# A change to a kernel

A Trainium2 kernel in raw Bass. Each change is traced through the code before it is run; then its result is given, and at the end why.

## The inputs

From the reference program:

~~~python
D_MODEL = 1024
BATCH = 1
SEQ = 256
DEPTH = 2
POOL_WINDOWS = (2, 4, 8, 16)
N_POOL_GROUPS = len(POOL_WINDOWS)
POOL_WIDTH = D_MODEL // 2
POOL_GROUP = POOL_WIDTH // N_POOL_GROUPS
POOL_OUT_GROUP = D_MODEL // N_POOL_GROUPS
ATTN_HEADS = 8
HEAD_DIM = 64
ATTN_WIDTH = ATTN_HEADS * HEAD_DIM
MOBA_BLOCK = 256
MOBA_TOPK = 3
Q_CHUNK = 16
N_BRANCHES = 2
IN_WIDTH = POOL_WIDTH + 3 * ATTN_WIDTH + N_BRANCHES * D_MODEL
PEER_HEADS = 8
PEER_NKEYS = 128
PEER_EXPERTS = PEER_NKEYS * PEER_NKEYS
PEER_QDIM = 256
PEER_HALF = PEER_QDIM // 2
PEER_TOPK = 16
TOKEN_CHUNK = 128
EPS = 1e-6
kernel_name = "hybrid_pool_moba_peer_trunk"
_drawn_inputs = setup_inputs
def setup_inputs(seed: int = 0) -> dict:
    key = jax.random.key(seed)
    ks = jax.random.split(key, 14)
    f = jnp.float32
    nrm = lambda k_, shape, s: jax.random.normal(k_, shape, f) * s
    return {
        "x": nrm(ks[0], (BATCH, SEQ, D_MODEL), 1.0),
        "mix_norm": 1.0 + nrm(ks[1], (DEPTH, D_MODEL), 0.02),
        "w_in": nrm(ks[2], (DEPTH, D_MODEL, IN_WIDTH), D_MODEL ** -0.5),
        "w_pool": nrm(ks[3], (DEPTH, N_POOL_GROUPS, POOL_GROUP, POOL_OUT_GROUP), POOL_GROUP ** -0.5),
        "pool_scale": 1.0 + nrm(ks[4], (DEPTH, D_MODEL), 0.02),
        "w_attn_up": nrm(ks[5], (DEPTH, ATTN_WIDTH, D_MODEL), ATTN_WIDTH ** -0.5),
        "w_out": nrm(ks[6], (DEPTH, D_MODEL, D_MODEL), D_MODEL ** -0.5),
        "ffn_norm": 1.0 + nrm(ks[7], (DEPTH, D_MODEL), 0.02),
        "peer_wq": nrm(ks[8], (DEPTH, D_MODEL, PEER_HEADS * PEER_QDIM), D_MODEL ** -0.5),
        "peer_keys": nrm(ks[9], (DEPTH, 2, PEER_NKEYS, PEER_HALF), PEER_HALF ** -0.5),
        "peer_u": nrm(ks[10], (DEPTH, PEER_EXPERTS, D_MODEL), D_MODEL ** -0.5),
        "peer_v": nrm(ks[11], (DEPTH, PEER_EXPERTS, D_MODEL), PEER_HEADS ** -0.5),
        "final_norm": 1.0 + nrm(ks[12], (D_MODEL,), 0.02),
    }
def setup_inputs(seed=0):
    import zlib
    import numpy as np
    out = dict(_drawn_inputs(seed))
    spreads = {}
    factors = {}
    for name, (base, spread) in spreads.items():
        noise = np.random.default_rng([zlib.crc32(name.encode()), seed]).standard_normal(out[name].shape)
        drawn = base * np.exp(spread * noise) if base else spread * noise
        out[name] = __import__('jax').numpy.asarray(drawn.astype(out[name].dtype))
    for name, factor in factors.items():
        out[name] = (out[name] * factor).astype(out[name].dtype)
    return out
~~~

## The kernel

This version passes the check below. Parts that the changes do not touch are left out, as marked.

~~~python
from contextlib import ExitStack
import numpy as np
import concourse.bass as bass
from concourse import mybir
F32 = mybir.dt.float32
U32 = mybir.dt.uint32
ALU = mybir.AluOpType
ACT = mybir.ActivationFunctionType
AX = mybir.AxisListType
P = 128
S = 256
NT = S // P
D = 1024
KC = D // P
HEADS, DH = 8, 64
WINDOWS = (2, 4, 8, 16)
NG = len(WINDOWS)
GOUT = D // NG
AW = HEADS * DH
NA = AW // P
PH, NK, TOPK = 8, 128, 16
NHP = 2 * PH
HK = PH * TOPK
EXPERTS = NK * NK
EPS = 1e-6
LOWEST = -3.0e38
MASKED = -1.0e30
BANK = 512
CW = 256
UPW = 512
IN_CHUNKS = (4 * AW + 2 * D) // CW
UP_CHUNKS = D // UPW
OUT_CHUNKS = D // CW
PQ_CHUNKS = PH * 2 * P // CW
C_P, C_Q, C_K, C_V = (i * AW // CW for i in range(4))
C_GATE = 4 * AW // CW
C_UP = IN_CHUNKS
C_OUT = C_UP + UP_CHUNKS
C_PQ = C_OUT + OUT_CHUNKS
CHUNKS = C_PQ + PQ_CHUNKS
W_SLOTS = 4
HEAD_PAIRS = [(hd, hd + 2) for hd in range(HEADS) if hd % 4 < 2]
RING = 16
HALF = RING // 2
TRIPS = HK // RING
A_HEAD = 1 + 2
A_P, A_Q, A_K, A_V, A_POOL = (A_HEAD + i for i in range(1, 6))
A_GATES = A_POOL + 2 * D // BANK
A_SOFT = A_GATES + HEADS // 2
A_O = A_SOFT + 1
A_MERGED = A_O + 2
A_H2 = A_MERGED + 2
A_PQ = [A_H2 + n for n in (1, 2, 4, 6)]
A_SCORE = [A_H2 + n for n in (3, 5, 7, 8)]
A_ALL = A_SCORE[-1]
C_ID = 0
C_IOTA = C_ID + P
C_DIST = C_IOTA + TOPK
C_BAND = C_DIST + NT * S
C_BASE = C_BAND + NT * NG * NT * P
# ... lines 61 to 76 left out
def build(nc, consts, x, mix_norm, w_in, w_pool, pool_scale, w_attn_up, w_out, ffn_norm, peer_wq,
# ... lines 78 to 81 left out
    with ExitStack() as ctx:
        def sb(name, shape, dt=F32):
            return ctx.enter_context(nc.sbuf_tensor(name, shape, dt))
        sems = []
        def sem(name):
            s = ctx.enter_context(nc.semaphore(name))
            sems.append(s)
            return s
        cst = sb("cst", [P, C_BASE + windows])
        ident = cst[:, C_ID:C_ID + P]
        iota16 = cst[:, C_IOTA:C_IOTA + TOPK]
        xs = sb("xs", [P, NT * D])
        hn = sb("hn", [P, D])
        hT = sb("hT", [P, KC, P])
        gains = sb("gains", [2 * KC, P])
# ... lines 97 to 100 left out
        keys = sb("keys", [P, 2, P])
# ... lines 102 to 113 left out
        sv = sb("sv", [P, NHP, TOPK])
        si = sb("si", [P, NHP, TOPK], U32)
        sif = sb("sif", [P, NHP, TOPK])
        cv = sb("cv", [P, PH, TOPK])
        ci = sb("ci", [P, HK], U32)
        cab = sb("cab", [P, 2, HK], U32)
        cabf = sb("cabf", [P, 2, HK])
        picked = sb("picked", [P, 2, HK])
        gsum = sb("gsum", [P, PH])
        base = sb("base", [P, 1])
        prob = sb("prob", [P, HK])
        expert = sb("expert", [P, HK], U32)
# ... lines 126 to 134 left out
        cand = buf3[:, :].rearrange("p (h n) -> p h n", h=PH)
        ring = sb("ring", [P, RING, D])
        tok = sb("tok", [P, D])
        prob_g = sb("prob_g", [P, HK])
        expert_g = sb("expert_g", [P, HK], U32)
        stage = sb("stage", [P, 2, HALF], U32)
        acc = sb("acc", [P, 2, D])
        dots = sb("dots", [P, HK])
        g1 = sb("g1", [P, HK])
        g2 = sb("g2", [P, HK])
        wgt = sb("wgt", [P, HK])
        abank = [ctx.enter_context(nc.psum_tensor(f"abank{i}", [P, BANK], F32)) for i in range(4)]
        vbank = [ctx.enter_context(nc.psum_tensor(f"vbank{i}", [P, BANK], F32)) for i in range(4)]
        row_landed = [ctx.enter_context(nc.semaphore(f"row_landed{i}")) for i in range(RING)]
        start_in = sem("start_in")
        cleared = sem("cleared")
        small_in = sem("small_in")
        SMALL = 6 * 16
        w_landed = [sem(f"w_landed{i}") for i in range(W_SLOTS)]
        w_used = sem("w_used")
        a_full, a_done = sem("a_full"), sem("a_done")
        v_full, v_done = sem("v_full"), sem("v_done")
# ... lines 157 to 169 left out
        handed = sem("handed")
        expert_ready = sem("expert_ready")
# ... lines 172 to 174 left out
        dve_step = sem("dve_step")
        u_step = sem("u_step")
        v_step = sem("v_step")
        staged = sem("staged")
        stage_seen = sem("stage_seen")
        x_final = sem("x_final")
        out_in = sem("out_in")
        def x_of(tile):
            return xs[:, bass.ds(tile * D, D)]
        def blocks(b):
            return b[:, :].rearrange("p (k n) -> p k n", n=P)
        def mix_sync(sp, lay):
            one = bass.ds(lay, 1)
            def chunk(c):
                if c >= W_SLOTS:
                    sp.wait_ge(w_used, c - W_SLOTS + 1)
                slot = wring[:, c % W_SLOTS, :]
                if C_UP <= c < C_OUT:
                    w, n, width = w_attn_up, c - C_UP, UPW
                else:
                    w, n = ((w_in, c) if c < C_UP else
                            (w_out, c - C_OUT) if c < C_PQ else (peer_wq, c - C_PQ))
                    width = CW
                sp.dma_start(slot.rearrange("p (k n) -> p k n", n=width),
                             w[one, :, n * width:(n + 1) * width].rearrange("l (k p) n -> p (l k) n", p=P)
                             ).then_inc(w_landed[c % W_SLOTS], 16)
            for n, g in enumerate((mix_norm, ffn_norm)):
                sp.dma_start(gains[n * KC:(n + 1) * KC, :], g[one, :].rearrange("l (k p) -> (l k) p", p=P)).then_inc(small_in, 16)
            for c in range(2):
                chunk(c)
            sp.dma_start(keys[:, :, :], peer_keys[one, :, :, :].rearrange("l a n d -> n (l a) d")).then_inc(small_in, 16)
            for c in range(2, W_SLOTS):
                chunk(c)
            sp.dma_start(wpool[:, :, :], w_pool[one, :, :, :].rearrange("l g c o -> c (l g) o")).then_inc(small_in, 16)
            sp.dma_start(gffn[:, :], ffn_norm[one, :].to_broadcast([P, D])).then_inc(small_in, 16)
            sp.dma_start(pscale[:, :], pool_scale[one, :].to_broadcast([P, D])).then_inc(small_in, 16)
            for c in range(W_SLOTS, CHUNKS):
                chunk(c)
        def mix_scalar(act, tile, copied, tanh):
            job = [0]
            def bank():
                act.wait_ge(a_full, job[0] + 1)
                return abank[job[0] % 4]
            def emptied(ins):
                ins.then_inc(a_done, 1)
                job[0] += 1
            def copy_out(dst, view=blocks, func=ACT.Copy, scale=1.0):
                emptied(act.activation(dst, view(bank()), func, scale=scale))
            def norm(n, junk):
                act.activation(junk, x_of(tile), ACT.Square, accum_out=stat[:, 0:1]).then_inc(ssq_done, 1)
                act.wait_ge(rinv_done, n + 1)
                act.activation(stat[:, 2:3], stat[:, 1:2], ACT.Sqrt).then_inc(root_done, 1)
                act.wait_ge(root_done, n + 1)
                act.activation(hn[:, :], x_of(tile), ACT.Copy, scale=stat[:, 2:3]).then_inc(hn_done, 1)
            def turned(n):
                for half in range(2):
# ... lines 231 to 235 left out
                    emptied(ins)
            copied()
            norm(0, gates[:, 0:D])
            act.wait_ge(small_in, SMALL)
            b = bank()
            act.activation(keysT[:, :, :], blocks(b)[:, 0:2, :], ACT.Copy)
            emptied(act.activation(gainT[:, :, :], b[:, 2 * P:2 * P + 2 * KC].rearrange("p (n k) -> p n k", n=2),
# ... lines 243 to 257 left out
            for hd in range(HEADS):
                act.activation(soft[:, hd, :], soft[:, hd, :], ACT.Copy,
                               scale=srec[:, hd:hd + 1]).then_inc(soft_done, 1)
            for hd in range(0, HEADS, 2):
                copy_out(softT[:, hd:hd + 2, :], lambda b: b[:, :].rearrange("p (h n) -> p h n", n=S))
# ... lines 263 to 271 left out
                    copy_out(pqT[:, 4 * n:4 * n + 4, :])
                if n >= 1:
                    copy_out(score[:, 4 * n - 4:4 * n, :])
            tanh()
            act.wait_ge(top_shift, 1)
            act.activation(prob[:, :], prob[:, :], ACT.Exp).then_inc(top_exp, 1)
        def mix_tensor(pe, tile):
            count = {"a": 0, "v": 0}
            banks = {"a": (abank, a_full, a_done), "v": (vbank, v_full, v_done)}
            def claim(kind):
                bank, _, done = banks[kind]
                n = count[kind]
                if n >= 4:
                    pe.wait_ge(done, n - 3)
                return bank[n % 4]
            def filled(kind, ins):
                ins.then_inc(banks[kind][1], 1)
                count[kind] += 1
            def turn(src, n):
                for k in range(0, n, 4):
                    b = claim("a")
                    for j in range(min(4, n - k)):
                        ins = pe.transpose(b[:, j * P:(j + 1) * P], src(k + j), ident)
                    filled("a", ins)
            def weights(c, width=CW):
                pe.wait_ge(w_landed[c % W_SLOTS], 16 * (c // W_SLOTS + 1))
                return wring[:, c % W_SLOTS, :].rearrange("p (k n) -> p k n", n=width)
            def through(c):
                pe.drain().then_inc(w_used, 1)
            def rows_by(c, kind):
                b = claim(kind)
                for m in range(BANK // CW):
                    w = weights(c + m)
                    for k in range(KC):
                        ins = pe.matmul(b[:, m * CW:(m + 1) * CW], hT[:, k, :], w[:, k, :],
                                        start=(k == 0), stop=(k == KC - 1))
                    if m == BANK // CW - 1:
                        filled(kind, ins)
                    through(c + m)
# ... lines 311 to 319 left out
                        filled("a", ins)
                    if lo + P == CW:
                        through(cc)
            pe.wait_ge(small_in, SMALL)
            b = claim("a")
            for a in range(2):
                pe.transpose(b[:, a * P:(a + 1) * P], keys[:, a, :], ident)
# ... lines 327 to 351 left out
            for c in range(C_GATE, C_UP, 2):
                rows_by(c, "a")
            pe.wait_ge(a_done, A_POOL)
            for g in range(0, NG, 2):
                b = claim("v")
                for m in range(2):
                    ins = pe.matmul(b[:, m * GOUT:(m + 1) * GOUT], mT[:, g + m, :], wpool[:, g + m, :],
# ... lines 359 to 398 left out
        def vector_side(dve):
            steps = [0]
            def step(ins):
                ins.then_inc(dve_step, 1)
                steps[0] += 1
            def settle():
                dve.wait_ge(dve_step, steps[0])
            return step, settle
        def mix_vector(dve, tile, window, step, settle):
            job = [0]
            def bank():
                dve.wait_ge(v_full, job[0] + 1)
                return vbank[job[0] % 4]
            def emptied(ins):
                ins.then_inc(v_done, 1)
                job[0] += 1
            def norm(n):
                dve.wait_ge(ssq_done, n + 1)
                step(dve.tensor_scalar(stat[:, 1:2], stat[:, 0:1], 1.0 / D, EPS, ALU.mult, ALU.add))
                settle()
                dve.reciprocal(stat[:, 1:2], stat[:, 1:2]).then_inc(rinv_done, 1)
            def first_norm():
                step(dve.tensor_copy(base[:, :], cst[:, bass.ds(window + C_BASE, 1)]))
                norm(0)
# ... lines 423 to 445 left out
            def branch_b():
                for n in range(2):
                    cols = slice(n * BANK, (n + 1) * BANK)
                    emptied(dve.tensor_tensor(tmp[:, cols], bank()[:, :],
                                              gates[:, D + n * BANK:D + (n + 1) * BANK], ALU.mult))
                    dve.wait_ge(v_done, job[0])
                    dve.tensor_tensor(hn[:, cols], hn[:, cols], tmp[:, cols], ALU.add).then_inc(merged_done, 1)
            def residual():
                for n in range(2):
                    part = xs[:, bass.ds(tile * D + n * BANK, BANK)]
                    dve.tensor_tensor(part, part, bank()[:, :], ALU.add).then_inc(x_mixed, 1)
                    job[0] += 1
                norm(1)
            def gained():
                dve.wait_ge(a_done, A_H2)
                step(dve.tensor_tensor(hn[:, :], hn[:, :], gffn[:, :], ALU.mult))
            def search(vals, idxs, data, rows):
                for lo in (0, 8):
                    if lo:
                        for r in rows:
                            step(dve.match_replace(data(r), vals(r)[:, 0:8], data(r), LOWEST))
                        settle()
                    for r in rows:
                        step(dve.max(vals(r)[:, lo:lo + 8], data(r)))
                    settle()
                    for r in rows:
                        step(dve.max_index(idxs(r)[:, lo:lo + 8], vals(r)[:, lo:lo + 8], data(r)))
                    settle()
            def key_search(n):
                dve.wait_ge(a_done, A_SCORE[n])
                search(lambda r: sv[:, r, :], lambda r: si[:, r, :], lambda r: score[:, r, :],
                       range(4 * n, 4 * n + 4))
            def keys_first():
                key_search(0)
                key_search(1)
            def keys_second():
                key_search(2)
                key_search(3)
            def sum_search(rows):
                search(lambda r: cv[:, r, :], lambda r: ci[:, r * TOPK:(r + 1) * TOPK],
                       lambda r: cand[:, r, :], rows)
            def sums_first():
                halves = sv[:, :, :].rearrange("p (h a) i -> p h a i", a=2)
                sums = cand[:, :, :].rearrange("p h (i j) -> p h i j", i=TOPK)
                first = halves[:, :, 0, :].unsqueeze(3).to_broadcast([P, PH, TOPK, TOPK])
                second = halves[:, :, 1, :].unsqueeze(2).to_broadcast([P, PH, TOPK, TOPK])
                step(dve.tensor_tensor(sums, first, second, ALU.add))
                step(dve.tensor_copy(sif[:, :, :], si[:, :, :]))
                settle()
                sum_search(range(PH // 2))
            def sums_second():
                sum_search(range(PH // 2, PH))
                p3 = prob[:, :].rearrange("p (h k) -> p h k", h=PH)
                dve.tensor_tensor(p3, cv[:, :, :], cv[:, :, 0:1].to_broadcast([P, PH, TOPK]),
                                  ALU.subtract).then_inc(top_shift, 1)
                step(dve.tensor_scalar(cab[:, 0, :], ci[:, :], 4, None, ALU.logical_shift_right))
                step(dve.tensor_scalar(cab[:, 1, :], ci[:, :], TOPK - 1, None, ALU.bitwise_and))
                settle()
                step(dve.tensor_copy(cabf[:, :, :], cab[:, :, :]))
                settle()
            hot = cand[:, :, :].rearrange("p h (k i) -> p (h k) i", i=TOPK)
            hot4 = cand[:, :, :].rearrange("p h (k i) -> p h k i", i=TOPK)
            ids = sif[:, :, :].rearrange("p (h a) i -> p h a i", a=2)
            def pick(a):
                step(dve.tensor_tensor(hot, cabf[:, a, :].unsqueeze(2).to_broadcast([P, HK, TOPK]),
                                       iota16.unsqueeze(1).to_broadcast([P, HK, TOPK]), ALU.is_equal))
                settle()
                step(dve.tensor_tensor(hot4, hot4,
                                       ids[:, :, a, :].unsqueeze(2).to_broadcast([P, PH, TOPK, TOPK]),
                                       ALU.mult))
                settle()
                step(dve.tensor_reduce(picked[:, a, :], hot, AX.X, ALU.add))
                settle()
            def pick_second():
                pick(1)
                step(dve.scalar_tensor_tensor(out=picked[:, 0, :], in0=picked[:, 0, :], scalar=float(NK),
                                              in1=picked[:, 1, :], op0=ALU.mult, op1=ALU.add))
                settle()
                dve.tensor_scalar(expert[:, :], picked[:, 0, :], base[:, 0:1], None,
                                  ALU.add).then_inc(expert_ready, 1)
                dve.wait_ge(top_exp, 1)
                p3 = prob[:, :].rearrange("p (h k) -> p h k", h=PH)
                step(dve.tensor_reduce(gsum[:, :], p3, AX.X, ALU.add))
                settle()
                step(dve.reciprocal(gsum[:, :], gsum[:, :]))
                settle()
                step(dve.tensor_tensor(p3, p3, gsum[:, :].unsqueeze(2).to_broadcast([P, PH, TOPK]), ALU.mult))
            return {"first_norm": first_norm, "scores": scores, "branch_a": branch_a,
                    "branch_b": branch_b, "residual": residual, "gained": gained,
                    "keys_first": keys_first, "keys_second": keys_second, "sums_first": sums_first,
                    "sums_second": sums_second, "pick_first": lambda: pick(0),
                    "pick_second": pick_second}
        def half_ring(pool, rows, half, source, nth):
            pool.tensor_copy(stage[:, half, :], source).then_inc(staged, 1)
            pool.wait_ge(staged, nth)
            pool.sem_inc(stage_seen, 1)
            for r in range(HALF):
                pool.indirect_dma_start(
                    ring[:, half * HALF + r, :], None, rows,
                    bass.IndirectOffsetOnAxis(ap=stage[:, half, r:r + 1], axis=0)
                ).then_inc(row_landed[half * HALF + r], 16)
        def gather_head(pool, after):
            pool.wait_ge(expert_ready, 1)
            for half in range(2):
                if after:
                    pool.wait_ge(v_step, HK - RING + (half + 1) * HALF)
                half_ring(pool, table_rows[0], half, expert[:, half * HALF:(half + 1) * HALF],
                          after + half + 1)
        def gather_pool(pool):
            pool.tensor_copy(expert_g[:, :], expert[:, :]).then_inc(expert_taken, 1)
            pool.wait_ge(expert_taken, 1)
            with pool.Fori(0, TRIPS - 1) as i:
                for half in range(2):
                    pool.wait_ge(u_step, i * RING + (half + 1) * HALF)
                    half_ring(pool, table_rows[0], half, expert_g[:, bass.ds(i * RING + (RING + half * HALF), HALF)],
                              i * 2 + (half + 1))
            for half in range(2):
                pool.wait_ge(u_step, HK - RING + (half + 1) * HALF)
                half_ring(pool, table_rows[1], half, expert_g[:, half * HALF:(half + 1) * HALF],
                          2 * TRIPS - 2 + half + 1)
            with pool.Fori(0, TRIPS - 1) as i:
                for half in range(2):
                    pool.wait_ge(v_step, i * RING + (half + 1) * HALF)
                    half_ring(pool, table_rows[1], half, expert_g[:, bass.ds(i * RING + (RING + half * HALF), HALF)],
                              i * 2 + (2 * TRIPS + half + 1))
        def gather_tanh(act):
            act.wait_ge(gelu_in, 1)
            act.activation(g2[:, :], g1[:, :], ACT.Tanh, scale=(2.0 / np.pi) ** 0.5).then_inc(tanh_done, 1)
        def gather_vector(dve, tile, window, step, settle):
            def landed(trip, slot):
                dve.wait_ge(row_landed[slot], window * (16 * 2 * TRIPS) + trip * 16 + 16)
            def hand_over():
                dve.tensor_copy(tok[:, :], hn[:, :]).then_inc(handed, 1)
                dve.tensor_copy(prob_g[:, :], prob[:, :]).then_inc(handed, 1)
                dve.wait_ge(handed, 2)
            def u_trip(n):
                for slot in range(RING):
                    landed(n, slot)
                    dve.scalar_tensor_tensor(
                        out=ring[:, slot, :], in0=ring[:, slot, :], scalar=1.0, in1=tok[:, :],
                        op0=ALU.mult, op1=ALU.mult,
                        accum_out=dots[:, bass.ds(n * RING + slot, 1)]).then_inc(u_step, 1)
            def weigh():
                dve.wait_ge(u_step, HK)
                step(dve.tensor_tensor(g1[:, :], dots[:, :], dots[:, :], ALU.mult))
                settle()
                step(dve.tensor_scalar(g1[:, :], g1[:, :], 0.044715, 1.0, ALU.mult, ALU.add))
                settle()
                dve.tensor_tensor(g1[:, :], g1[:, :], dots[:, :], ALU.mult).then_inc(gelu_in, 1)
                step(dve.scalar_tensor_tensor(out=wgt[:, :], in0=dots[:, :], scalar=0.5, in1=prob_g[:, :],
                                              op0=ALU.mult, op1=ALU.mult))
                step(dve.memset(acc[:, 0, :], 0.0))
                settle()
                dve.wait_ge(tanh_done, 1)
                step(dve.scalar_tensor_tensor(out=wgt[:, :], in0=g2[:, :], scalar=1.0, in1=wgt[:, :],
                                              op0=ALU.add, op1=ALU.mult))
                settle()
            def v_trip(n, first):
                for slot in range(RING):
                    landed(n + TRIPS, slot)
                    if not (first and slot == 0):
                        dve.wait_ge(v_step, n * RING + slot)
                    dve.scalar_tensor_tensor(
                        out=acc[:, (slot + 1) % 2, :], in0=ring[:, slot, :],
                        scalar=wgt[:, bass.ds(n * RING + slot, 1)], in1=acc[:, slot % 2, :],
                        op0=ALU.mult, op1=ALU.add).then_inc(v_step, 1)
            def close():
                dve.wait_ge(v_step, HK)
                dve.tensor_tensor(x_of(tile), x_of(tile), acc[:, 0, :], ALU.add).then_inc(x_final, 1)
            return hand_over, u_trip, weigh, v_trip, close
        def clear_all():
            numbers = [s.num for s in sems]
            assert numbers == list(range(numbers[0], numbers[0] + len(sems)))
            nc.sync.sem_clear(range(numbers[0], numbers[-1] + 1))
            nc.all_engine_barrier(sem_only=True)
        with nc.Block(no_gpsimd_drain=True) as block:
            @block.sync
            def _(sp):
                sp.dma_start(xs[:, :].rearrange("p (t d) -> p t d", t=NT),
                             x[0].rearrange("(t p) d -> p t d", p=P)).then_inc(start_in, 16)
                sp.dma_start(cst[:, :], consts).then_inc(start_in, 16)
                mix_sync(sp, 0)
            @block.gpsimd
            def _(pool):
                gather_head(pool, 0)
            @block.scalar
            def _(act):
                mix_scalar(act, 0, lambda: act.wait_ge(start_in, 32), lambda: None)
            @block.tensor
            def _(pe):
                pe.wait_ge(start_in, 32)
                pe.wait_ge(cleared, 3)
                mix_tensor(pe, 0)
            @block.vector
            def _(dve):
                dve.memset(p_sb[:, AW:], 0.0).then_inc(cleared, 1)
                dve.memset(v_sb[:, AW:], 0.0).then_inc(cleared, 1)
                dve.memset(kT[:, :, P:], 0.0).then_inc(cleared, 1)
                dve.wait_ge(start_in, 32)
                step, settle = vector_side(dve)
                for piece in mix_vector(dve, 0, 0, step, settle).values():
                    piece()
                    settle()
        clear_all()
        with nc.Fori(0, windows - 1) as w:
# ... lines 651 to 653 left out
            @block.sync
            def _(sp):
                mix_sync(sp, mix_layer)
            @block.gpsimd
            def _(pool):
                gather_pool(pool)
                gather_head(pool, 4 * TRIPS - 2)
            @block.scalar
            def _(act):
                mix_scalar(act, mix_tile, lambda: act.wait_ge(handed, 2), lambda: gather_tanh(act))
            @block.tensor
            def _(pe):
                mix_tensor(pe, mix_tile)
            @block.vector
            def _(dve):
                step, settle = vector_side(dve)
                hand_over, u_trip, weigh, v_trip, close = gather_vector(dve, w % NT, w, step, settle)
                pieces = mix_vector(dve, mix_tile, w + 1, step, settle)
                def piece(name):
                    pieces[name]()
                    settle()
                hand_over()
                piece("first_norm")
                dve.wait_ge(expert_taken, 1)
                for n, after in enumerate((None, None, "scores", None, "branch_a", "branch_b", "residual",
                                           "gained")):
                    u_trip(n)
                    if after:
                        piece(after)
                weigh()
                for n, after in enumerate((None, "keys_first", "keys_second", "sums_first", "sums_second",
                                           "pick_first", "pick_second", None)):
                    v_trip(n, n == 0)
                    if after:
                        piece(after)
                close()
            block_of_window.__exit__(None, None, None)
            clear_all()
        last = windows - 1
        with nc.Block(no_gpsimd_drain=True) as block:
            def normed(t):
                return buf3[:, t * D:(t + 1) * D]
            def final_norm_scalar(act, t):
                act.activation(gates[:, 0:D], x_of(t), ACT.Square, accum_out=stat[:, 0:1]).then_inc(ssq_done, 1)
                act.wait_ge(rinv_done, t + 1)
                act.activation(stat[:, 2:3], stat[:, 1:2], ACT.Sqrt).then_inc(root_done, 1)
            @block.sync
            def _(sp):
                sp.dma_start(gffn[:, :], final_norm.unsqueeze(0).to_broadcast([P, D])).then_inc(small_in, 16)
                for t in range(NT):
                    sp.wait_ge(hn_done, t + 1)
                    sp.dma_start(out[0, t * P:(t + 1) * P, :], normed(t)).then_inc(out_in, 16)
                sp.wait_ge(out_in, 16 * NT)
            @block.gpsimd
            def _(pool):
                gather_pool(pool)
            @block.scalar
            def _(act):
                final_norm_scalar(act, 0)
                gather_tanh(act)
                act.wait_ge(x_final, 1)
                final_norm_scalar(act, 1)
            @block.vector
            def _(dve):
                step, settle = vector_side(dve)
                hand_over, u_trip, weigh, v_trip, close = gather_vector(dve, NT - 1, last, step, settle)
                def norm(t):
                    dve.wait_ge(ssq_done, t + 1)
                    step(dve.tensor_scalar(stat[:, 1:2], stat[:, 0:1], 1.0 / D, EPS, ALU.mult, ALU.add))
                    settle()
                    dve.reciprocal(stat[:, 1:2], stat[:, 1:2]).then_inc(rinv_done, 1)
                    dve.wait_ge(root_done, t + 1)
                    dve.scalar_tensor_tensor(out=normed(t), in0=x_of(t), scalar=stat[:, 2:3], in1=gffn[:, :],
                                             op0=ALU.mult, op1=ALU.mult).then_inc(hn_done, 1)
                hand_over()
                dve.wait_ge(small_in, 16)
                norm(0)
                with dve.Fori(0, TRIPS) as n:
                    u_trip(n)
                weigh()
                v_trip(0, True)
                with dve.Fori(1, TRIPS) as n:
                    v_trip(n, False)
                close()
                norm(1)
_INS = ["x", "mix_norm", "w_in", "w_pool", "pool_scale", "w_attn_up", "w_out", "ffn_norm", "peer_wq",
        "peer_keys", "peer_u", "peer_v", "final_norm"]
def kernel(**inputs):
# ... lines 742 to 745 left out
    for name, a in [("consts", constants(inputs["mix_norm"].shape[0]))] + [(n, inputs[n]) for n in _INS]:
        a = np.ascontiguousarray(a)
        arrays[f"in_{name}"] = a
        args.append(nc.dram_tensor(f"in_{name}", a.shape, mybir.dt.from_np(a.dtype), kind="ExternalInput").ap())
    out = nc.dram_tensor("trunk_out", (1, S, D), F32, kind="ExternalOutput").ap()
# ... lines 751 to 754 left out
~~~

## The check

Each version is built for the chip and then run in the instruction-level simulator with its race detector on. The run must end, and the outputs must be finite and agree with the reference within bounds. A version can fail by a data race, a semaphore race, a deadlock, NaN or inf, wrong values, a read of memory that it has not written, or a refusal by the build. The simulator fills memory that was never written with NaN and refuses most reads of bytes that still belong to an earlier tile. The race detector takes semaphore waits and drains, with what follows from them, as order. Queue order serves between TensorE's matmuls and transposes, except in the row-tile case below; on another engine it does not order a compute instruction's write after an earlier compute instruction's read, whatever the distance. It also counts as data races, when nothing orders them, two engines on one PSUM bank and 32-partition quadrant, reads included; two matmuls from different row tiles of one tiling mode into one bank and quadrant; and two Pool instructions in which different Q7 cores both read or both write the same 16 partitions, the cores being counted from each operand's start partition. A wait on an engine's compute instruction covers its earlier compute instructions. Most reads of SBUF or PSUM bytes last written under another tensor's name are refused, padding included.

## Change 1, to the kernel above

~~~diff
--- before.py
+++ after.py
@@ -43,6 +43,11 @@
 RING = 16
 HALF = RING // 2
 TRIPS = HK // RING
+PE_SLOTS = (1, 4, 7, 9, 12, 15)
+DVE_SLOTS = tuple(r for r in range(RING) if r not in PE_SLOTS)
+PE_HALF, DVE_HALF = len(PE_SLOTS) // 2, len(DVE_SLOTS) // 2
+DIAGS = 3
+V_BRANCHES = 8
 A_HEAD = 1 + 2
 A_P, A_Q, A_K, A_V, A_POOL = (A_HEAD + i for i in range(1, 6))
 A_GATES = A_POOL + 2 * D // BANK
@@ -138,7 +143,8 @@
         prob_g = sb("prob_g", [P, HK])
         expert_g = sb("expert_g", [P, HK], U32)
         stage = sb("stage", [P, 2, HALF], U32)
-        acc = sb("acc", [P, 2, D])
+        acc = sb("acc", [P, D])
+        diag = sb("diag", [P, DIAGS, P])
         dots = sb("dots", [P, HK])
         g1 = sb("g1", [P, HK])
         g2 = sb("g2", [P, HK])
@@ -147,9 +153,12 @@
         vbank = [ctx.enter_context(nc.psum_tensor(f"vbank{i}", [P, BANK], F32)) for i in range(4)]
         row_landed = [ctx.enter_context(nc.semaphore(f"row_landed{i}")) for i in range(RING)]
         start_in = sem("start_in")
+        x_in = sem("x_in")
+        x_rest_in = sem("x_rest_in")
         cleared = sem("cleared")
+        first_in = sem("first_in")
         small_in = sem("small_in")
-        SMALL = 6 * 16
+        FIRST, SMALL = 3 * 16, 3 * 16
         w_landed = [sem(f"w_landed{i}") for i in range(W_SLOTS)]
         w_used = sem("w_used")
         a_full, a_done = sem("a_full"), sem("a_done")
@@ -175,6 +184,9 @@
         dve_step = sem("dve_step")
         u_step = sem("u_step")
         v_step = sem("v_step")
+        wgt_done = sem("wgt_done")
+        diag_done = sem("diag_done")
+        v_summed = sem("v_summed")
         staged = sem("staged")
         stage_seen = sem("stage_seen")
         x_final = sem("x_final")
@@ -183,7 +195,7 @@
             return xs[:, bass.ds(tile * D, D)]
         def blocks(b):
             return b[:, :].rearrange("p (k n) -> p k n", n=P)
-        def mix_sync(sp, lay):
+        def mix_sync(sp, lay, between=lambda: None):
             one = bass.ds(lay, 1)
             def chunk(c):
                 if c >= W_SLOTS:
@@ -199,18 +211,17 @@
                              w[one, :, n * width:(n + 1) * width].rearrange("l (k p) n -> p (l k) n", p=P)
                              ).then_inc(w_landed[c % W_SLOTS], 16)
             for n, g in enumerate((mix_norm, ffn_norm)):
-                sp.dma_start(gains[n * KC:(n + 1) * KC, :], g[one, :].rearrange("l (k p) -> (l k) p", p=P)).then_inc(small_in, 16)
-            for c in range(2):
+                sp.dma_start(gains[n * KC:(n + 1) * KC, :], g[one, :].rearrange("l (k p) -> (l k) p", p=P)).then_inc(first_in, 16)
+            sp.dma_start(keys[:, :, :], peer_keys[one, :, :, :].rearrange("l a n d -> n (l a) d")).then_inc(first_in, 16)
+            for c in range(W_SLOTS):
                 chunk(c)
-            sp.dma_start(keys[:, :, :], peer_keys[one, :, :, :].rearrange("l a n d -> n (l a) d")).then_inc(small_in, 16)
-            for c in range(2, W_SLOTS):
-                chunk(c)
+            between()
             sp.dma_start(wpool[:, :, :], w_pool[one, :, :, :].rearrange("l g c o -> c (l g) o")).then_inc(small_in, 16)
             sp.dma_start(gffn[:, :], ffn_norm[one, :].to_broadcast([P, D])).then_inc(small_in, 16)
             sp.dma_start(pscale[:, :], pool_scale[one, :].to_broadcast([P, D])).then_inc(small_in, 16)
             for c in range(W_SLOTS, CHUNKS):
                 chunk(c)
-        def mix_scalar(act, tile, copied, tanh):
+        def mix_scalar(act, tile, copied, early, late):
             job = [0]
             def bank():
                 act.wait_ge(a_full, job[0] + 1)
@@ -236,7 +247,6 @@
                     emptied(ins)
             copied()
             norm(0, gates[:, 0:D])
-            act.wait_ge(small_in, SMALL)
             b = bank()
             act.activation(keysT[:, :, :], blocks(b)[:, 0:2, :], ACT.Copy)
             emptied(act.activation(gainT[:, :, :], b[:, 2 * P:2 * P + 2 * KC].rearrange("p (n k) -> p n k", n=2),
@@ -272,9 +282,10 @@
                     copy_out(pqT[:, 4 * n:4 * n + 4, :])
                 if n >= 1:
                     copy_out(score[:, 4 * n - 4:4 * n, :])
-            tanh()
+            early()
             act.wait_ge(top_shift, 1)
             act.activation(prob[:, :], prob[:, :], ACT.Exp).then_inc(top_exp, 1)
+            late()
         def mix_tensor(pe, tile):
             count = {"a": 0, "v": 0}
             banks = {"a": (abank, a_full, a_done), "v": (vbank, v_full, v_done)}
@@ -320,7 +331,7 @@
                         filled("a", ins)
                     if lo + P == CW:
                         through(cc)
-            pe.wait_ge(small_in, SMALL)
+            pe.wait_ge(first_in, FIRST)
             b = claim("a")
             for a in range(2):
                 pe.transpose(b[:, a * P:(a + 1) * P], keys[:, a, :], ident)
@@ -352,6 +363,7 @@
             for c in range(C_GATE, C_UP, 2):
                 rows_by(c, "a")
             pe.wait_ge(a_done, A_POOL)
+            pe.wait_ge(small_in, SMALL)
             for g in range(0, NG, 2):
                 b = claim("v")
                 for m in range(2):
@@ -475,54 +487,63 @@
                 dve.wait_ge(a_done, A_SCORE[n])
                 search(lambda r: sv[:, r, :], lambda r: si[:, r, :], lambda r: score[:, r, :],
                        range(4 * n, 4 * n + 4))
-            def keys_first():
+            HH, KK = PH // 2, HK // 2
+            def sum_search(half):
+                heads = slice(half * HH, (half + 1) * HH)
+                halves = sv[:, :, :].rearrange("p (h a) i -> p h a i", a=2)[:, heads]
+                sums = cand[:, heads, :].rearrange("p h (i j) -> p h i j", i=TOPK)
+                first = halves[:, :, 0, :].unsqueeze(3).to_broadcast([P, HH, TOPK, TOPK])
+                second = halves[:, :, 1, :].unsqueeze(2).to_broadcast([P, HH, TOPK, TOPK])
+                step(dve.tensor_tensor(sums, first, second, ALU.add))
+                step(dve.tensor_copy(sif[:, 2 * half * HH:2 * (half + 1) * HH, :],
+                                     si[:, 2 * half * HH:2 * (half + 1) * HH, :]))
+                settle()
+                search(lambda r: cv[:, r, :], lambda r: ci[:, r * TOPK:(r + 1) * TOPK],
+                       lambda r: cand[:, r, :], range(half * HH, (half + 1) * HH))
+                cols = slice(half * KK, (half + 1) * KK)
+                step(dve.tensor_scalar(cab[:, 0, cols], ci[:, cols], 4, None, ALU.logical_shift_right))
+                step(dve.tensor_scalar(cab[:, 1, cols], ci[:, cols], TOPK - 1, None, ALU.bitwise_and))
+                settle()
+                step(dve.tensor_copy(cabf[:, :, cols], cab[:, :, cols]))
+                settle()
+            def pick(half):
+                cols, heads = slice(half * KK, (half + 1) * KK), slice(half * HH, (half + 1) * HH)
+                hot = cand[:, heads, :].rearrange("p h (k i) -> p (h k) i", i=TOPK)
+                hot4 = cand[:, heads, :].rearrange("p h (k i) -> p h k i", i=TOPK)
+                ids = sif[:, :, :].rearrange("p (h a) i -> p h a i", a=2)[:, heads]
+                for a in range(2):
+                    step(dve.tensor_tensor(hot, cabf[:, a, cols].unsqueeze(2).to_broadcast([P, KK, TOPK]),
+                                           iota16.unsqueeze(1).to_broadcast([P, KK, TOPK]), ALU.is_equal))
+                    settle()
+                    step(dve.tensor_tensor(hot4, hot4,
+                                           ids[:, :, a, :].unsqueeze(2).to_broadcast([P, HH, TOPK, TOPK]),
+                                           ALU.mult))
+                    settle()
+                    step(dve.tensor_reduce(picked[:, a, cols], hot, AX.X, ALU.add))
+                    settle()
+                step(dve.scalar_tensor_tensor(out=picked[:, 0, cols], in0=picked[:, 0, cols], scalar=float(NK),
+                                              in1=picked[:, 1, cols], op0=ALU.mult, op1=ALU.add))
+                settle()
+                dve.tensor_scalar(expert[:, cols], picked[:, 0, cols], base[:, 0:1], None,
+                                  ALU.add).then_inc(expert_ready, 1)
+                dve.wait_ge(expert_ready, half + 1)
+            def keys_a():
                 key_search(0)
                 key_search(1)
-            def keys_second():
+            def sums_a():
+                sum_search(0)
+            def pick_a():
+                pick(0)
+            def keys_b():
                 key_search(2)
                 key_search(3)
-            def sum_search(rows):
-                search(lambda r: cv[:, r, :], lambda r: ci[:, r * TOPK:(r + 1) * TOPK],
-                       lambda r: cand[:, r, :], rows)
-            def sums_first():
-                halves = sv[:, :, :].rearrange("p (h a) i -> p h a i", a=2)
-                sums = cand[:, :, :].rearrange("p h (i j) -> p h i j", i=TOPK)
-                first = halves[:, :, 0, :].unsqueeze(3).to_broadcast([P, PH, TOPK, TOPK])
-                second = halves[:, :, 1, :].unsqueeze(2).to_broadcast([P, PH, TOPK, TOPK])
-                step(dve.tensor_tensor(sums, first, second, ALU.add))
-                step(dve.tensor_copy(sif[:, :, :], si[:, :, :]))
-                settle()
-                sum_search(range(PH // 2))
-            def sums_second():
-                sum_search(range(PH // 2, PH))
+            def sums_b():
+                sum_search(1)
                 p3 = prob[:, :].rearrange("p (h k) -> p h k", h=PH)
                 dve.tensor_tensor(p3, cv[:, :, :], cv[:, :, 0:1].to_broadcast([P, PH, TOPK]),
                                   ALU.subtract).then_inc(top_shift, 1)
-                step(dve.tensor_scalar(cab[:, 0, :], ci[:, :], 4, None, ALU.logical_shift_right))
-                step(dve.tensor_scalar(cab[:, 1, :], ci[:, :], TOPK - 1, None, ALU.bitwise_and))
-                settle()
-                step(dve.tensor_copy(cabf[:, :, :], cab[:, :, :]))
-                settle()
-            hot = cand[:, :, :].rearrange("p h (k i) -> p (h k) i", i=TOPK)
-            hot4 = cand[:, :, :].rearrange("p h (k i) -> p h k i", i=TOPK)
-            ids = sif[:, :, :].rearrange("p (h a) i -> p h a i", a=2)
-            def pick(a):
-                step(dve.tensor_tensor(hot, cabf[:, a, :].unsqueeze(2).to_broadcast([P, HK, TOPK]),
-                                       iota16.unsqueeze(1).to_broadcast([P, HK, TOPK]), ALU.is_equal))
-                settle()
-                step(dve.tensor_tensor(hot4, hot4,
-                                       ids[:, :, a, :].unsqueeze(2).to_broadcast([P, PH, TOPK, TOPK]),
-                                       ALU.mult))
-                settle()
-                step(dve.tensor_reduce(picked[:, a, :], hot, AX.X, ALU.add))
-                settle()
-            def pick_second():
+            def pick_b():
                 pick(1)
-                step(dve.scalar_tensor_tensor(out=picked[:, 0, :], in0=picked[:, 0, :], scalar=float(NK),
-                                              in1=picked[:, 1, :], op0=ALU.mult, op1=ALU.add))
-                settle()
-                dve.tensor_scalar(expert[:, :], picked[:, 0, :], base[:, 0:1], None,
-                                  ALU.add).then_inc(expert_ready, 1)
                 dve.wait_ge(top_exp, 1)
                 p3 = prob[:, :].rearrange("p (h k) -> p h k", h=PH)
                 step(dve.tensor_reduce(gsum[:, :], p3, AX.X, ALU.add))
@@ -530,11 +551,9 @@
                 step(dve.reciprocal(gsum[:, :], gsum[:, :]))
                 settle()
                 step(dve.tensor_tensor(p3, p3, gsum[:, :].unsqueeze(2).to_broadcast([P, PH, TOPK]), ALU.mult))
-            return {"first_norm": first_norm, "scores": scores, "branch_a": branch_a,
-                    "branch_b": branch_b, "residual": residual, "gained": gained,
-                    "keys_first": keys_first, "keys_second": keys_second, "sums_first": sums_first,
-                    "sums_second": sums_second, "pick_first": lambda: pick(0),
-                    "pick_second": pick_second}
+            pieces = (first_norm, scores, branch_a, branch_b, residual, gained, keys_a, sums_a, pick_a,
+                      keys_b, sums_b, pick_b)
+            return {f.__name__: f for f in pieces}
         def half_ring(pool, rows, half, source, nth):
             pool.tensor_copy(stage[:, half, :], source).then_inc(staged, 1)
             pool.wait_ge(staged, nth)
@@ -548,7 +567,8 @@
             pool.wait_ge(expert_ready, 1)
             for half in range(2):
                 if after:
-                    pool.wait_ge(v_step, HK - RING + (half + 1) * HALF)
+                    pool.wait_ge(v_step, (2 * TRIPS - 1 + half) * DVE_HALF)
+                    pool.wait_ge(v_summed, (2 * TRIPS - 1 + half) * PE_HALF)
                 half_ring(pool, table_rows[0], half, expert[:, half * HALF:(half + 1) * HALF],
                           after + half + 1)
         def gather_pool(pool):
@@ -565,12 +585,35 @@
                           2 * TRIPS - 2 + half + 1)
             with pool.Fori(0, TRIPS - 1) as i:
                 for half in range(2):
-                    pool.wait_ge(v_step, i * RING + (half + 1) * HALF)
+                    pool.wait_ge(v_step, i * (2 * DVE_HALF) + (half + 1) * DVE_HALF)
+                    pool.wait_ge(v_summed, i * (2 * PE_HALF) + (half + 1) * PE_HALF)
                     half_ring(pool, table_rows[1], half, expert_g[:, bass.ds(i * RING + (RING + half * HALF), HALF)],
                               i * 2 + (2 * TRIPS + half + 1))
         def gather_tanh(act):
             act.wait_ge(gelu_in, 1)
             act.activation(g2[:, :], g1[:, :], ACT.Tanh, scale=(2.0 / np.pi) ** 0.5).then_inc(tanh_done, 1)
+        def diag_trip(act, n, first=False):
+            if first:
+                act.wait_ge(wgt_done, 1)
+            for q, slot in enumerate(PE_SLOTS):
+                if not (first and q < DIAGS):
+                    act.wait_ge(v_summed, n * len(PE_SLOTS) + (q - DIAGS + 1))
+                act.activation(diag[:, q % DIAGS, :], ident, ACT.Copy,
+                               scale=wgt[:, bass.ds(n * RING + slot, 1)]).then_inc(diag_done, 1)
+        def gather_tensor(pe, window):
+            def trip(n, first=False, last=False):
+                for q, slot in enumerate(PE_SLOTS):
+                    pe.wait_ge(diag_done, n * len(PE_SLOTS) + (q + 1))
+                    pe.wait_ge(row_landed[slot], window * (16 * 2 * TRIPS) + n * 16 + (TRIPS * 16 + 16))
+                    for m in range(2):
+                        ins = pe.matmul(vbank[2 + m][:, :], diag[:, q % DIAGS, :],
+                                        ring[:, slot, m * BANK:(m + 1) * BANK],
+                                        start=first and q == 0, stop=last and q == len(PE_SLOTS) - 1)
+                    ins.then_inc(v_summed, 1)
+            trip(0, first=True)
+            with pe.Fori(1, TRIPS - 1) as n:
+                trip(n)
+            trip(TRIPS - 1, last=True)
         def gather_vector(dve, tile, window, step, settle):
             def landed(trip, slot):
                 dve.wait_ge(row_landed[slot], window * (16 * 2 * TRIPS) + trip * 16 + 16)
@@ -594,24 +637,29 @@
                 dve.tensor_tensor(g1[:, :], g1[:, :], dots[:, :], ALU.mult).then_inc(gelu_in, 1)
                 step(dve.scalar_tensor_tensor(out=wgt[:, :], in0=dots[:, :], scalar=0.5, in1=prob_g[:, :],
                                               op0=ALU.mult, op1=ALU.mult))
-                step(dve.memset(acc[:, 0, :], 0.0))
+                step(dve.memset(acc[:, :], 0.0))
                 settle()
                 dve.wait_ge(tanh_done, 1)
-                step(dve.scalar_tensor_tensor(out=wgt[:, :], in0=g2[:, :], scalar=1.0, in1=wgt[:, :],
-                                              op0=ALU.add, op1=ALU.mult))
-                settle()
+                dve.scalar_tensor_tensor(out=wgt[:, :], in0=g2[:, :], scalar=1.0, in1=wgt[:, :],
+                                         op0=ALU.add, op1=ALU.mult).then_inc(wgt_done, 1)
+                dve.wait_ge(wgt_done, 1)
             def v_trip(n, first):
-                for slot in range(RING):
+                for q, slot in enumerate(DVE_SLOTS):
                     landed(n + TRIPS, slot)
-                    if not (first and slot == 0):
-                        dve.wait_ge(v_step, n * RING + slot)
-                    dve.scalar_tensor_tensor(
-                        out=acc[:, (slot + 1) % 2, :], in0=ring[:, slot, :],
-                        scalar=wgt[:, bass.ds(n * RING + slot, 1)], in1=acc[:, slot % 2, :],
-                        op0=ALU.mult, op1=ALU.add).then_inc(v_step, 1)
+                    if not (first and q < 2):
+                        dve.wait_ge(v_step, n * len(DVE_SLOTS) + (q - 1))
+                    total = x_of(tile) if q % 2 == 0 else acc[:, :]
+                    dve.scalar_tensor_tensor(out=total, in0=ring[:, slot, :],
+                                             scalar=wgt[:, bass.ds(n * RING + slot, 1)], in1=total,
+                                             op0=ALU.mult, op1=ALU.add).then_inc(v_step, 1)
             def close():
-                dve.wait_ge(v_step, HK)
-                dve.tensor_tensor(x_of(tile), x_of(tile), acc[:, 0, :], ALU.add).then_inc(x_final, 1)
+                dve.wait_ge(v_step, TRIPS * len(DVE_SLOTS))
+                step(dve.tensor_tensor(x_of(tile), x_of(tile), acc[:, :], ALU.add))
+                settle()
+                dve.wait_ge(v_summed, TRIPS * len(PE_SLOTS))
+                for m in range(2):
+                    part = xs[:, bass.ds(tile * D + m * BANK, BANK)]
+                    dve.tensor_tensor(part, part, vbank[2 + m][:, :], ALU.add).then_inc(x_final, 1)
             return hand_over, u_trip, weigh, v_trip, close
         def clear_all():
             numbers = [s.num for s in sems]
@@ -621,19 +669,21 @@
         with nc.Block(no_gpsimd_drain=True) as block:
             @block.sync
             def _(sp):
-                sp.dma_start(xs[:, :].rearrange("p (t d) -> p t d", t=NT),
-                             x[0].rearrange("(t p) d -> p t d", p=P)).then_inc(start_in, 16)
+                sp.dma_start(xs[:, 0:D], x[0, 0:P, :]).then_inc(x_in, 16)
                 sp.dma_start(cst[:, :], consts).then_inc(start_in, 16)
-                mix_sync(sp, 0)
+                mix_sync(sp, 0, between=lambda: sp.dma_start(
+                    xs[:, D:].rearrange("p (t d) -> p t d", d=D),
+                    x[0, P:, :].rearrange("(t p) d -> p t d", p=P)).then_inc(x_rest_in, 16))
+                sp.wait_ge(x_rest_in, 16)
             @block.gpsimd
             def _(pool):
                 gather_head(pool, 0)
             @block.scalar
             def _(act):
-                mix_scalar(act, 0, lambda: act.wait_ge(start_in, 32), lambda: None)
+                mix_scalar(act, 0, lambda: act.wait_ge(x_in, 16), lambda: None, lambda: None)
             @block.tensor
             def _(pe):
-                pe.wait_ge(start_in, 32)
+                pe.wait_ge(start_in, 16)
                 pe.wait_ge(cleared, 3)
                 mix_tensor(pe, 0)
             @block.vector
@@ -641,7 +691,8 @@
                 dve.memset(p_sb[:, AW:], 0.0).then_inc(cleared, 1)
                 dve.memset(v_sb[:, AW:], 0.0).then_inc(cleared, 1)
                 dve.memset(kT[:, :, P:], 0.0).then_inc(cleared, 1)
-                dve.wait_ge(start_in, 32)
+                dve.wait_ge(start_in, 16)
+                dve.wait_ge(x_in, 16)
                 step, settle = vector_side(dve)
                 for piece in mix_vector(dve, 0, 0, step, settle).values():
                     piece()
@@ -660,10 +711,20 @@
                 gather_head(pool, 4 * TRIPS - 2)
             @block.scalar
             def _(act):
-                mix_scalar(act, mix_tile, lambda: act.wait_ge(handed, 2), lambda: gather_tanh(act))
+                def early():
+                    gather_tanh(act)
+                    diag_trip(act, 0, True)
+                    with act.Fori(1, TRIPS - 2) as n:
+                        diag_trip(act, n)
+                def late():
+                    with act.Fori(TRIPS - 2, TRIPS) as n:
+                        diag_trip(act, n)
+                mix_scalar(act, mix_tile, lambda: act.wait_ge(handed, 2), early, late)
             @block.tensor
             def _(pe):
                 mix_tensor(pe, mix_tile)
+                pe.wait_ge(v_done, V_BRANCHES)
+                gather_tensor(pe, w)
             @block.vector
             def _(dve):
                 step, settle = vector_side(dve)
@@ -681,8 +742,8 @@
                     if after:
                         piece(after)
                 weigh()
-                for n, after in enumerate((None, "keys_first", "keys_second", "sums_first", "sums_second",
-                                           "pick_first", "pick_second", None)):
+                for n, after in enumerate(("keys_a", "sums_a", "pick_a", "keys_b", "sums_b", "pick_b",
+                                           None, None)):
                     v_trip(n, n == 0)
                     if after:
                         piece(after)
@@ -711,8 +772,14 @@
             def _(act):
                 final_norm_scalar(act, 0)
                 gather_tanh(act)
-                act.wait_ge(x_final, 1)
+                diag_trip(act, 0, True)
+                with act.Fori(1, TRIPS) as n:
+                    diag_trip(act, n)
+                act.wait_ge(x_final, 2)
                 final_norm_scalar(act, 1)
+            @block.tensor
+            def _(pe):
+                gather_tensor(pe, last)
             @block.vector
             def _(dve):
                 step, settle = vector_side(dve)
~~~

### Trace

1. Hunks in order.
- Constants: `PE_SLOTS` has 6 entries and `DVE_SLOTS` the other 10, with `PE_HALF` 3, `DVE_HALF` 5, `DIAGS` 3, `V_BRANCHES` 8.
- `acc` shrinks to [P, D]; `diag` [P, 3, 128] is new.
- New semaphores are `x_in`, `x_rest_in`, `first_in`, `wgt_done`, `diag_done` and `v_summed`; `SMALL` becomes 48.
- `mix_sync` reorders its loads and gains `between`. `mix_scalar` loses its `small_in` wait and gains `early`/`late`. `mix_tensor` waits `first_in` first and `small_in` before the pool matmuls.
- Searches and picks are split by half of the heads; `expert_ready` rises twice.
- Pool waits on `v_step` and `v_summed`. `diag_trip` (ACT) and `gather_tensor` (PE, `vbank[2]`, `vbank[3]`) are new.
- `weigh`, `v_trip` and `close` are rewritten; x loads in two DMAs; the blocks are rewired.

2. Space and semaphores. `acc` frees 4096 bytes per partition and `diag` takes 1536, so SBUF shrinks. All six new semaphores are made by `sem(...)` after `row_landed`, so the contiguity assert holds and `clear_all` covers them.

3. Loads. `first_in` receives two gains and keys, 48 = `FIRST`; `small_in` receives wpool, gffn and pscale, 48 = `SMALL`. The three small loads precede chunk 4, the first with a `w_used` wait, so PE cannot starve. ACT's dropped wait: its first read is `bank()`, filled by PE after `first_in`. DVE reads `gffn` in `gained`, after v banks that PE filled past `small_in`. `branch_a`, presumably where `pscale` is read, is left out; pool results reach the v banks only after that wait.

4. x in halves. `xs[:, 0:D]` raises `x_in`, which ACT and DVE wait for. The constants raise `start_in` to 16, which PE and DVE wait for. The second half goes to `xs[:, D:]`, and block 0 works on tile 0 only. Does the clear meet an open increment? `sp.wait_ge(x_rest_in, 16)` ends SP's stream before the barrier. Both views have t = 1, so the shapes agree at [128, 1, 1024].

5. Ring counts. Slots 0-7 hold PE 1, 4, 7 and DVE 0, 2, 3, 5, 6; slots 8-15 hold PE 9, 12, 15 and five of DVE's. Pool at i=0, half 0 waits `v_step` 5 and `v_summed` 3; at i=6, half 1, 70 and 42. The head waits (15, 16)·5 = 75, 80 and (15, 16)·3 = 45, 48. Each covers exactly the half being refilled. Those consumers had waited each slot's `row_landed`, so the eight DMAs that read `stage[:, half]` have also finished before it is overwritten.

6. Row counters. `row_landed` is never cleared. PE in window 1, trip 3 waits 256 + 48 + 144 = 448; DVE's `landed(3 + 8, slot)` gives 256 + 176 + 16 = 448. The next increment for a slot is issued only after its consumer's count, so no later DMA can fill in for an earlier one.

7. `diag` reuse. Product g = 6n + q uses slot g % 3, since 6 is a multiple of 3. ACT waits `v_summed` ≥ g − 2, so product g − 3 has finished. Trip 0, q=3 waits 1; trip 1, q=0 waits 4; trip 7, q=5 waits 45. PE waits `diag_done` ≥ g + 1 before reading. The first three writes have no wait, but a barrier stands between them and the previous window's readers. `wgt` is covered by `wgt_done`. ACT `Copy` with a [P, 1] scale is the form already used with `srec`; here the offset comes from a register.

8. PSUM. Could DVE still be reading banks 2 and 3 when PE starts? The v jobs appear as four score pairs, two pool jobs (`range(0, NG, 2)`) and two in `branch_b`; `scores` and `branch_a` are left out, so the first six rest on the shapes. Residual raises `x_mixed`, not `v_done`, and as jobs 8 and 9 uses banks 0 and 1. `v_done` ≥ 8 therefore covers jobs 6 and 7 in banks 2 and 3, and is reachable.

9. Accumulation. `start` is true only for trip 0, q=0, once per bank. No other matmul starts a group in these banks until the block ends, so the bits the Trainium skill's PSUM page describes stay set over all 48 products. Output is 512 fp32, one bank, and the operands are SBUF fp32. The diagonal is symmetric, so the product is wgt times row. The increment sits on the second matmul, which completes after the first. `close` reads both banks after `v_summed` 48, when PE has no more writes.

10. DVE chains. Op 10n + q alternates between x and `acc`; ten is even, so parity persists. It waits for 10n + q − 1 completions, which includes op 10n + q − 2, the previous writer of the same total. Trip 0, q=0 and q=1 have no wait: `acc`'s memset is settled, and x of this tile was last written in an earlier block. The two sums start from x and 0, so `x + acc + PSUM` counts x once. `close` waits `v_step` 80, then settles the first add before the two halves.

11. Deadlock through the new ACT order. ACT builds trips 0 to 5 before waiting for `top_shift`, and DVE's `pick_b` after trip 5 waits for `top_exp`. Trip 5's last diagonal waits `v_summed` 33, needing rows through slot 7 of trip 5. Those need `v_step` 45 and `v_summed` 27, both met by trip 4, ahead of `sums_b`. DVE's trip 5 half 1 needs `v_step` 50 and `v_summed` 30, supplied by trip 4 and `early`. `top_shift` follows in `sums_b`, so the exponential can run; `late` then supplies trips 6 and 7. No cycle closes.

12. Search split. Half 0 uses heads 0-3, rows 0-7 of `sv`/`si`, found by key searches 0 and 1. `sif` takes rows 0:8, `cab` columns 0:64, candidates heads 0:4. Half 1 takes the complements. Each `hot` is [P, 64, 16] and `hot4` [P, 4, 16, 16], matching their broadcasts. Every dependent pair has `settle()` between. `expert_ready` ≥ 1 means columns 0:64 are ready, and `gather_head` reads 0:16. The overwrite of `expert` follows `expert_taken`.

13. A moved write: `sums_a` writes `cand`, a view of `buf3`, before `keys_b` has read score rows 8-15. In block 0 it may run while PE and ACT still work on later scores. Does `buf3` share bytes with `score` or `pqT`? The lines that define the buffers (126 to 134) are left out; nothing printed shows such an overlap, and this remains unsettled.

14. Last block. ACT builds 48 diagonals, PE consumes them, and `x_final` reaches 2 through the two halves of `close`. ACT waits 2 before its square over tile 1. PE needs no `v_done` there, since the banks are idle after the barrier. The final DVE trips use register n from 1, so their smallest wait is 9.

15. Weighing. No printed line yields a fault. The riskiest new access is PE accumulating into `vbank[2]` and `vbank[3]` inside the mixing block, closed by `pe.wait_ge(v_done, V_BRANCHES)` before and `dve.wait_ge(v_summed, TRIPS * len(PE_SLOTS))` after. The hidden layout of `buf3` is the main reserve. The forecast is that the version passes.

Verdict before the run: it passes the check (chance of passing: 83 in 100).

### Result

The version passed the check.

## Why change 1 passed

A near version failed with a semaphore race:

~~~text
SemaphoreRace: SP (I-61) increments semaphore 117:x_in from 16 to 32 and is not ordered after Activation (I-178)'s wait for it >= 16, which can be met by SP (I-52) (incremented it to 16) and also by this update: on hardware the wait may pass after either.
~~~

From that version to this one:

~~~diff
--- before.py
+++ after.py
@@ -155,4 +155,5 @@
         start_in = sem("start_in")
         x_in = sem("x_in")
+        x_rest_in = sem("x_rest_in")
         cleared = sem("cleared")
         first_in = sem("first_in")
@@ -673,6 +674,6 @@
                 mix_sync(sp, 0, between=lambda: sp.dma_start(
                     xs[:, D:].rearrange("p (t d) -> p t d", d=D),
-                    x[0, P:, :].rearrange("(t p) d -> p t d", p=P)).then_inc(x_in, 16))
-                sp.wait_ge(x_in, 32)
+                    x[0, P:, :].rearrange("(t p) d -> p t d", p=P)).then_inc(x_rest_in, 16))
+                sp.wait_ge(x_rest_in, 16)
             @block.gpsimd
             def _(pool):
~~~

The place easiest to break is the split load of `x`. ACT starts on tile 0 after `act.wait_ge(x_in, 16)`, while SP later issues a second DMA for `xs[:, D:]` with nothing ordering it after that wait or after the first DMA's increments. In this version the second DMA ends in `.then_inc(x_rest_in, 16)`, so `x_in` has one writer and 16 can only mean that tile 0 landed.

The near version put both DMAs on `x_in`. Its message names SP (I-61) raising it from 16 to 32, unordered after Activation (I-178)'s wait, which I-52 or I-61 could meet. `sp.wait_ge(x_in, 32)` stood only on SP and ordered nothing for ACT.

The deciding rule is in the message and in the Trainium skill's DMA page: a DMA's 16 increments come from engines that finish separately, so two DMAs in flight on one semaphore can fill an intermediate count between them. In the mixing blocks `first_in` and `small_in` do collect three DMAs each, but every printed wait there asks for the full sum, 48; in the last block one DMA raises `small_in`, and its wait asks for 16.

The first block closes `x_rest_in` with `sp.wait_ge(x_rest_in, 16)` before `clear_all()`, and the barrier precedes tile 1's first use. The simulator pass settles nothing about the chip.

The trace in hindsight. The forecast was right. Recounted against the code: pool waits 70/42 and 75, 80/45, 48, the row count 448, diagonal waits 1, 4, 45 and the `v_done` total 8. Step 4 covers the deciding lines: it gives each half its own semaphore and finds the wait before the clear. It never asks whether the second DMA could meet a wait for the first, so the main hazard is closed only implicitly. Step 15 ranks the PSUM accumulation as riskiest instead. Step 8 rested partly on `scores` and `branch_a`, and step 13 on the unseen buffer lines; for `cand` against late score rows, the pass shows no fault in the simulator.

To carry over. When one DMA is split so that an engine can start on the first part, check that the semaphore behind that partial wait is raised by no later DMA that is ordered neither after the wait nor after the increments the wait counts; with such a DMA, only a wait for the full sum may share.
